# Two-layer mixer: top-k attention and gated linear attention, then gated recurrence

A Trainium2 kernel in raw Bass, and a series of changes to it. Each change is traced through the code, then its result is given.

The kernel runs one sequence of 1024 tokens through an even layer, which joins top-k masked attention with gated linear attention, and an odd layer with a gated linear recurrence. Each engine has its own instruction stream, and counted semaphores order every hand-over between them. The attention part walks 33 steps of up to two units, where a unit is one head of a pair and one block of 128 queries; head 1 runs one step behind head 0. For each unit the tensor engine forms logits in `ps`, the vector engine masks them and takes the maximum, the scalar engine exponentiates, and the tensor engine transposes the probabilities in turns of up to four blocks and accumulates their product with `v` in bank 7, from which `attended` writes the scaled result to `a_nat`. The projection of the next pair is cut into parts that the tensor engine issues between those turns.

## The inputs

The reference program's inputs, by name, type and shape:

~~~text
x: float32 [1, 1024, 1024]
rel_bias: float32 [32, 8]
pre_norm: float32 [2, 1024]
post_norm: float32 [2, 1024]
even_w_in: float32 [1, 1024, 4184]
even_gate_w2: float32 [1, 16, 256]
even_gate_b2: float32 [1, 256]
even_w_out: float32 [1, 1024, 1024]
odd_w_in: float32 [1, 1024, 2048]
odd_conv_w: float32 [1, 4, 1024]
odd_conv_b: float32 [1, 1024]
odd_w_a: float32 [1, 4, 256, 256]
odd_b_a: float32 [1, 1024]
odd_w_x: float32 [1, 4, 256, 256]
odd_b_x: float32 [1, 1024]
odd_lambda: float32 [1, 1024]
odd_w_out: float32 [1, 1024, 1024]
~~~

## The kernel

This version passes the check below. Parts that the changes do not touch are left out, as marked.

~~~python
from contextlib import ExitStack, contextmanager
from itertools import zip_longest
import numpy as np
import concourse.bass as bass
from concourse import mybir
F32 = mybir.dt.float32
F32R = mybir.dt.float32r
BF16 = mybir.dt.bfloat16
I32 = mybir.dt.int32
ALU = mybir.AluOpType
ACT = mybir.ActivationFunctionType
P = 128
T = 1024
D = 1024
NT = T // P
KD = D // P
HALF = 512
A_HEADS, A_DIM = 8, 64
PAIRS = A_HEADS // 2
TOPK = 256
B_HEADS, B_KEY, B_VAL = 4, 64, 128
CHUNK = 64
NCH = T // CHUNK
RANK = 16
BUCKETS, MAX_DIST = 32, 128
NEAR = 2 * P
LRU_BLOCKS = 4
EPS = 1e-6
LRU_C = 8.0
NEG = -3.0e38
AQ, AK, AV, AG = 0, 512, 1024, 1536
IQ, IK, BQ, BV, BG, BLR = 2048, 2560, 2632, 3144, 3656, 4168
IW_BLR_AT = 96
QBS = list(range(TOPK // P, NT))
GROUPS = ([2, 5, 7], [3, 4, 6])
COL = {qb: n for n, qb in enumerate(GROUPS[0] + GROUPS[1])}
BITS = 31
LOGIT_SCALE = (A_DIM ** -0.5, 1.0)
def pieces(w):
    return (1, w) if w <= HALF else (2, w // 2)
class Tally:
    def __init__(self, sem):
        self.sem, self.n = sem, 0
    def __call__(self, ins, by=1):
        ins.then_inc(self.sem, by)
        self.n = self.n + by
        return ins
@contextmanager
def rounds(eng, count, *per_round):
    bases = [t.n for t, _ in per_round]
    with eng.Fori(0, count) as i:
        for (t, step), base in zip(per_round, bases):
            t.n = base + i * step
        yield i
    for (t, step), base in zip(per_round, bases):
        t.n = base + count * step
def build(nc, x, rel_bias, pre_norm, post_norm, even_w_in, even_gate_w2, gate_b2, even_w_out,
          odd_w_in, odd_channels, odd_w_a, odd_w_x, odd_w_out, near_buckets, out):
    ctx = ExitStack()
    KB = 1024
    BASE = 16512
    R0, R1, R2, R3 = BASE, BASE + 64 * KB, BASE + 128 * KB, BASE + 168 * KB
    R4 = R3 + 39424
    def at(name, shape, dt, offset):
        return nc.alloc_sbuf_tensor_at(name, shape, dt, offset=offset)
    def dram(name, shape):
        return nc.dram_tensor(name, shape, F32).ap()
    def sem(name):
        return ctx.enter_context(nc.semaphore(name))
# ... lines 70 to 105 left out
    score16 = at("score16", [P, o1], BF16, R3 + (o1 + 3 * P) * 4 + 4 * KB)
    v = at("v", [P, NT, A_HEADS * A_DIM], F32, R3 + (o1 + 3 * P) * 4 + 4 * KB)
    def score_of(qb):
        return score[:, sc_off[qb]:sc_off[qb] + (qb + 1) * P]
    def mask_of(qb):
        return score_of(qb) if qb in QBS else low_mask[:, qb * P:(2 * qb + 1) * P]
# ... lines 112 to 115 left out
    SM = R1 + 40 * KB + 256
# ... lines 117 to 142 left out
    prob = at("prob", [P, 4, T], F32, R1 + 32 * KB)
    pT = at("pT", [P, 2, HALF], F32, R1 + 48 * KB)
    near = at("near", [P, 4, NEAR], F32, R1 + 52 * KB)
    a_nat = at("a_nat", [P, NT, A_HEADS * A_DIM], F32, R1)
    mixT = at("mixT", [P, KD, T], F32, R1 + 16 * KB)
    g_back = at("g_back", [P, NT, B_HEADS * B_VAL], F32, R3)
# ... lines 149 to 189 left out
    ps = ctx.enter_context(nc.psum_tensor("ps", [P, 8, HALF], F32))
# ... lines 191 to 196 left out
    def row(a):
        return bass.AP(tensor=a.tensor, offset=a.offset, ap=[[0, P], [1, D]])
    C_BQK, C_BV, C_AG, C_BG, C_AV, C_PAIR, C_WOE, C_ODD, C_WOO = 4, 8, 12, 16, 20, 24, 32, 40, 56
    def dst_slot(c):
        return c % 2 if C_AV <= c < C_WOE else c % 4
    Q_IQ, Q_MIX, Q_IW, Q_BQK, Q_BV, Q_AG, Q_BG, Q_GATE, Q_AV, Q_PAIR = 0, 8, 10, 11, 19, 35, 43, 51, 55, 71
# ... lines 203 to 221 left out
    ik_twice = sem("ik_twice")
    sc_full, relu_done, acc_done, diag_done, upper_done = (sem(n) for n in ("sc_full", "relu_done", "acc_done", "diag_done", "upper_done"))
    mask_ready, mask_low, near_base = sem("mask_ready"), sem("mask_low"), sem("near_base")
    gate_out = [sem("gate_out0"), sem("gate_out1")]
    w2_in = sem("w2_in")
    gla_const, ln_ready, cum_ready, exp_ready, decs_ready = (sem(n) for n in ("gla_const", "ln_ready", "cum_ready", "exp_ready", "decs_ready"))
    kn_full, kn_ready, att_full, att_ready, u_full, st_ready, o_full, o_out, gla_norm, gla_scaled = (
        sem(n) for n in ("kn_full", "kn_ready", "att_full", "att_ready", "u_full", "st_ready", "o_full", "o_out", "gla_norm", "gla_scaled"))
    gla_root, upper_used = sem("gla_root"), sem("upper_used")
    gla_out = [sem("gla_out0"), sem("gla_out1")]
    near_in = [sem(f"near_in{i}") for i in range(4)]
    near_ready = sem("near_ready")
    s_full, s_masked, max_ready, exp_done = ([sem(f"{n}{e}") for e in range(2)] for n in ("s_full", "s_masked", "max_ready", "exp_done"))
    turn_full, turn_out, pv_done, out_done = sem("turn_full"), sem("turn_out"), sem("pv_done"), sem("out_done")
    gt_in = [sem("gt_in0"), sem("gt_in1")]
    g_back_in, sig_done, silu_done, mixT_full, mix_done = (sem(n) for n in ("g_back_in", "sig_done", "silu_done", "mixT_full", "mix_done"))
    row_in, units_begun = sem("row_in"), sem("units_begun")
    ms_hi, ms_lo, mix_full, post_rms, post_done, x1_ready = (sem(n) for n in ("ms_hi", "ms_lo", "mix_full", "post_rms", "post_done", "x1_ready"))
    x1_in, x1_out = [sem("x1_in0"), sem("x1_in1")], [sem("x1_out0"), sem("x1_out1")]
    rms1_ready, h1_ready, h1_turned, h1h_done, h1l_done = (sem(n) for n in ("rms1_ready", "h1_ready", "h1_turned", "h1h_done", "h1l_done"))
    par_in, lam_1, lam_3 = sem("par_in"), sem("lam_1"), sem("lam_3")
    gw_in, gw_hi, gw_lo, gw_used = sem("gw_in"), sem("gw_hi"), sem("gw_lo"), sem("gw_used")
    xr_ready, conv_done, xch_done, xcl_done = sem("xr_ready"), sem("conv_done"), sem("xch_done"), sem("xcl_done")
    odd_full, xr_pad, sgg_done, silu_g_done = sem("odd_full"), sem("xr_pad"), sem("sgg_done"), sem("silu_g_done")
    gate_full, gate_sig, decay_done, tanh_done, ratio_done, mult_done, y_done = (
        sem(n) for n in ("gate_full", "gate_sig", "decay_done", "tanh_done", "ratio_done", "mult_done", "y_done"))
    x2_in, o2_out = [sem("x2_in0"), sem("x2_in1")], [sem("o2_out0"), sem("o2_out1")]
    ys_hi, ys_lo, mix2_full, post2_rms, post2_done, x2_ready = (sem(n) for n in ("ys_hi", "ys_lo", "mix2_full", "post2_rms", "post2_done", "x2_ready"))
    dve_step, act_step, pool_step, pe_step = sem("dve_step"), sem("act_step"), sem("pool_step"), sem("pe_step")
    S_BANK = [2, 4]
    IX_BANK = [2, 4, 6]
    TURN_BANK = [1, 6]
    def PAIR_BANK(p, f):
        return (0, 7)[f % 2] if p == 0 else 0
    def keys(qb):
        return max(NEAR, (qb + 1) * P)
    NW = PAIRS * NT
    STEPS = NW + 1
    UNITS, TURNS, units_at, turns_of = [], [], [], []
    for a in range(STEPS):
        units_at.append([])
        for e in range(2):
            if 0 <= a - e < NW:
                p, qb = divmod(a - e, NT)
                units_at[-1].append(len(UNITS))
                turns_of.append([])
                for first in range(0, qb + 1, 4):
                    turns_of[-1].append(len(TURNS))
                    TURNS.append((len(UNITS), first, min(4, qb + 1 - first)))
                UNITS.append((p, e, qb))
    NU, NG = len(UNITS), len(TURNS)
    def nth(u):
        p, e, qb = UNITS[u]
        return p * NT + qb
    def turns_at(a):
        return [g for u in units_at[a] for g in turns_of[u]] if 0 <= a < STEPS else []
    def unit_of(n, e):
        return UNITS.index((n // NT, e, n % NT))
    def buffer_of(u):
        p, e, qb = UNITS[u]
        return (nth(u) + e) % 2 * 2 + e
    def filler(a):
        p, i = divmod(a, NT)
        return [(p + 1, (2 * i + n) // 4, (2 * i + n) % 4) for n in range(2)] if p + 1 < PAIRS else []
    block = ctx.enter_context(nc.Block())
    @block.sync
    def _(sp):
        def load_raw(c):
            if c >= 2:
                sp.wait_ge(w_lo, c - 1)
            starts = {0: IQ, C_BQK: BQ, C_BV: BV, C_AG: AG, C_BG: BG, C_AV: AV}
            if c < C_PAIR:
                at_col = starts[c // 4 * 4] + c % 4 * P
                src = w_even[:, :, at_col:at_col + P]
            elif c < C_WOE:
                at_col = (AQ, AK)[c % 2] + (c - C_PAIR) // 2 * P
                src = w_even[:, :, at_col:at_col + P]
            elif c < C_ODD or c >= C_WOO:
                k = c - (C_WOE if c < C_ODD else C_WOO)
                w = even_w_out if c < C_ODD else odd_w_out
                sp.dma_start(raw_row[:, c % 2, :], w[0, k * P:(k + 1) * P, :]).then_inc(raw_in[c % 2], 16)
                return
            else:
                n, j = divmod(c - C_ODD, 4)
                at_col = j // 2 * D + (2 * n + j % 2) * P
                src = w_odd[:, :, at_col:at_col + P]
            sp.dma_start(raw[:, c % 2, :, :], src).then_inc(raw_in[c % 2], 16)
        def load_x(t):
            if t >= 2:
                sp.wait_ge(h_ready, t - 1)
            sp.dma_start(xt0[:, t % 2, :], x[0, t * P:(t + 1) * P, :]).then_inc(x_in[t % 2], 16)
        sp.dma_start(wpre0[:, :], row(pre_norm[0])).then_inc(small_in, 16)
        load_x(0)
        load_x(1)
        load_raw(0)
        load_raw(1)
        for t in range(2, NT):
            load_x(t)
        sp.dma_start(rawm[:, :, 0:BQ - IK], w_even[:, :, IK:BQ]).then_inc(mixed_in, 16)
        sp.dma_start(rawm[:, :, IW_BLR_AT:IW_BLR_AT + RANK], w_even[:, :, BLR:BLR + RANK]).then_inc(mixed_in, 16)
        sp.wait_ge(bias_row, 1)
        sp.dma_start(bias_d, brow[:, :].unsqueeze(1).to_broadcast([A_HEADS, P, 3 * P])).then_inc(bias_out, 16)
        for c in range(4):
            load_raw(c + 2)
        sp.wait_ge(proj_free, Q_IW)
        sp.dma_start(ikH[64:P, :].bitcast(F32), ikH[0:64, :].bitcast(F32)).then_inc(ik_twice, 16)
        sp.dma_start(ikL[64:P, :].bitcast(F32), ikL[0:64, :].bitcast(F32)).then_inc(ik_twice, 16)
        sp.wait_ge(mixed_lo, 1)
        sp.dma_start(w2[IW_BLR_AT:IW_BLR_AT + RANK, :, :], even_gate_w2[0].rearrange("r (a c) -> r a c", a=2)).then_inc(w2_in, 16)
        for c in range(6, C_AG + 3):
            load_raw(c)
        for c in range(C_AG, C_AV):
            for hf in range(2):
# ... lines 335 to 346 left out
        def load_near(p):
            for e in range(2):
                if p >= 2:
                    sp.wait_ge(near_ready, UNITS.index((p - 2, e, NT - 1)) + 1)
                sp.dma_start(near[:, p % 2 * 2 + e, :], bass.AP(tensor=bias_d.tensor, offset=(2 * p + e) * P * 3 * P + P - 1,
                                                                ap=[[3 * P - 1, P], [1, NEAR]])).then_inc(near_in[p % 2 * 2 + e], 16)
# ... lines 353 to 366 left out
        load_raw(C_ODD + 1)
        sp.wait_ge(out_done, NU)
        sp.dma_start(g_back[:, :, :], gla_d.rearrange("(t p) n -> p t n", p=P)).then_inc(g_back_in, 16)
        sp.dma_start(wpost[:, :], row(post_norm[0])).then_inc(row_in, 16)
# ... lines 371 to 376 left out
        for t in range(NT + 2):
            if t < NT:
# ... lines 379 to 381 left out
                sp.dma_start(xt1[:, t % 2, :], x[0, t * P:(t + 1) * P, :]).then_inc(x1_in[t % 2], 16)
            if t >= 1 and t - 1 < NT:
                u = t - 1
                sp.wait_ge(x1_ready, u + 1)
# ... lines 386 to 389 left out
        def load_gates(n):
            for g, w in enumerate((odd_w_a, odd_w_x)):
                sp.dma_start(gw_raw[:, g, :, :], w[0, n].rearrange("(k p) e -> p k e", p=P)).then_inc(gw_in, 16)
        load_gates(0)
# ... lines 394 to 414 left out
    def _(pool):
# ... lines 416 to 437 left out
        low(5)
        for n, qb in enumerate(QBS):
            pool.wait_ge(acc_done, A_HEADS * (n + 1))
            diag = score_of(qb)[:, qb * P:(qb + 1) * P]
# ... lines 442 to 489 left out
        def near_bias(u):
            p, e, qb = UNITS[u]
            w = min(NEAR, (qb + 1) * P)
            pool.wait_ge(near_in[p % 2 * 2 + e], 16 * (p // 2 + 1))
            if e:
                pool.wait_ge(s_masked[0], nth(u) + 1)
            elif p:
                pool.wait_ge(s_masked[1], nth(u) - NT + 1)
            dst = mask_of(qb)[:, (qb + 1) * P - w:]
            pool.tensor_tensor(dst, nearm[:, qb, NEAR - w:NEAR], near[:, p % 2 * 2 + e, NEAR - w:NEAR], ALU.add).then_inc(near_ready, 1)
        low(C_PAIR + 2)
        near_bias(0)
        for a in range(1, STEPS):
            for u in units_at[a]:
                near_bias(u)
            p, i = divmod(a, NT)
            if a == 1:
                low(C_PAIR + 3)
            if i == 6 and p + 2 < PAIRS:
                low(C_PAIR + 2 * p + 4)
            if i == 1 and 1 <= p < PAIRS - 1:
                low(C_PAIR + 2 * p + 3)
            if 25 <= a < 33:
# ... lines 513 to 524 left out
        def low_odd(c, s):
            pool.wait_ge(w_hi, c + 1)
            pool.tensor_tensor(wL[:, s, :, :], raw[:, s % 2, :, :], wH[:, s, :, :].bitcast(F32), ALU.subtract).then_inc(w_lo, 1)
        def low_gates(n):
            pool.wait_ge(gw_hi, n + 1)
            pool.tensor_tensor(gwL[:, :, :, :], gw_raw[:, :, :, :], gwH[:, :, :, :].bitcast(F32), ALU.subtract).then_inc(gw_lo, 1)
        def odd_weights(n, last):
            low_odd(C_ODD + 4 * n + 2, 2)
            low_odd(C_ODD + 4 * n + 3, 3)
            low_gates(n)
            if not last:
                low_odd(C_ODD + 4 * n + 4, 0)
                low_odd(C_ODD + 4 * n + 5, 1)
# ... lines 538 to 549 left out
    def _(act):
# ... lines 551 to 564 left out
        def own(ins):
            steps(ins)
            act.wait_ge(act_step, steps.n)
        def square(t, tile, ss, junk):
            own(act.activation(junk[:, :], tile, ACT.Square, accum_out=ss[:, t:t + 1]))
        def root(t, ss, done):
            act.activation(rms[:, t:t + 1], ss[:, t:t + 1], ACT.Sqrt, bias=epst, scale=1.0 / D).then_inc(done, 1)
# ... lines 572 to 575 left out
        def norm0(t):
            act.wait_ge(x_in[t % 2], 16 * (t // 2 + 1))
            square(t, xt0[:, t % 2, :], ssq, junk0)
            root(t, ssq, rms_ready)
# ... lines 580 to 656 left out
        def av_out(s, t):
            q = Q_AV + NT * s + t
            act.wait_ge(proj_full, q + 1)
            act.activation(v[:, t, s * NEAR:(s + 1) * NEAR], ps[:, q % 2, 0:NEAR], ACT.Copy).then_inc(proj_free, 1)
# ... lines 661 to 704 left out
        def split_pair(p, f):
            hf, j = divmod(f, 2)
            act.wait_ge(proj_full, Q_PAIR + 4 * p + f + 1)
            if p >= 2:
                act.wait_ge(s_full[1], NT * (p - 1))
            act.activation(qkH[p % 2][:, j, hf * HALF:(hf + 1) * HALF], ps[:, PAIR_BANK(p, f), :], ACT.Copy,
                           scale=LOGIT_SCALE[j]).then_inc(proj_high, 1)
        def high_pair(c):
            act.wait_ge(raw_in[c % 2], 16 * (c // 2 + 1))
            act.wait_ge(proj_full, Q_PAIR + 4 * ((c - C_PAIR) // 2 - 1) + 3 + c % 2)
            act.activation(wH[:, c % 2, :, :], raw[:, c % 2, :, :], ACT.Copy).then_inc(w_hi, 1)
        def exponent(u):
            p, e, qb = UNITS[u]
            i, w = buffer_of(u), (qb + 1) * P
            act.wait_ge(max_ready[e], nth(u) + 1)
            act.activation(prob[:, i, 0:w], prob[:, i, 0:w], ACT.Exp, bias=nmx[:, i:i + 1],
                           accum_out=lsum[:, i:i + 1]).then_inc(exp_done[e], 1)
        def copy_turned(g):
            m = TURNS[g][2]
            act.wait_ge(turn_full, g + 1)
            if g >= 2:
                act.wait_ge(pv_done, g - 1)
            act.activation(pT[:, g % 2, 0:m * P], ps[:, TURN_BANK[g % 2], 0:m * P], ACT.Copy).then_inc(turn_out, 1)
        for f in range(4):
            split_pair(0, f)
            if f >= 2:
                high_pair(C_PAIR + f)
        for a in range(STEPS + 1):
            p, i = divmod(a, NT)
            if a >= 2 and a % 2 == 0 and (a - 2) // NT + 1 < PAIRS:
                split_pair((a - 2) // NT + 1, (a - 2) % NT // 2)
            before = [turns_of[u] for u in units_at[a - 1]] if a else []
            now = units_at[a] if a < STEPS else []
            for n in range(2):
                if n < len(before):
                    for g in before[n]:
                        copy_turned(g)
                if n < len(now):
                    exponent(now[n])
            if i == 6 and p + 2 < PAIRS:
                high_pair(C_PAIR + 2 * p + 4)
            if i == 0 and 1 <= p < PAIRS - 1:
                high_pair(C_PAIR + 2 * p + 3)
            if 25 <= a < 33:
# ... lines 749 to 757 left out
        def split_mix(t):
            if t >= 2:
                act.wait_ge(mix_full, t - 1)
            act.activation(msH[:, t % 2, :, :], mixT[:, :, t * P:(t + 1) * P], ACT.Copy).then_inc(ms_hi, 1)
# ... lines 762 to 780 left out
        def high_odd(c, s, n):
            act.wait_ge(odd_full, 3 + 2 * (c - C_ODD - 2))
            act.activation(wH[:, s, :, :], raw[:, s % 2, :, :], ACT.Copy).then_inc(w_hi, 1)
        def gates_of(n, j):
            J = 2 * n + j
# ... lines 786 to 794 left out
        def root_of(n, j):
            act.wait_ge(ratio_done, 2 * n + j + 1)
            act.activation(t_r[:, :], t_t[:, :], ACT.Sqrt).then_inc(mult_done, 1)
        def xr_of(n, j):
            for hf in range(2):
                act.wait_ge(odd_full, 5 + 8 * n + 2 * j + hf + 1)
                act.wait_ge(conv_done, 1 + 2 * n + j)
                act.activation(xr[:, 3 + hf * HALF:3 + (hf + 1) * HALF], ps[:, hf, :], ACT.Copy).then_inc(xr_ready, 1)
        def xch_of(n, j):
            act.wait_ge(gate_full, 1 + 4 * n)
            act.wait_ge(conv_done, 1 + 2 * n + j + 1)
            act.activation(xcH[:, j, :], xc[:, j, :], ACT.Copy).then_inc(xch_done, 1)
        def second_weights(n):
            for m in (2, 3):
                act.wait_ge(raw_in[m % 2], 16 * (2 * n + C_ODD // 2 + 2))
                high_odd(C_ODD + 4 * n + m, m, n)
        def gate_weights(n):
            act.wait_ge(gw_in, 32 * n + 32)
            act.wait_ge(gate_full, 1 + 4 * n)
            act.activation(gwH[:, :, :, :], gw_raw[:, :, :, :], ACT.Copy).then_inc(gw_hi, 1)
        def next_weights(n, j):
            act.wait_ge(raw_in[j], 16 * (2 * n + C_ODD // 2 + 3))
            high_odd(C_ODD + 4 * n + 4 + j, j, n)
        def silu_of(n, j):
            act.wait_ge(y_done, 2 * n + j + 1)
            for hf in range(2):
                act.wait_ge(odd_full, 5 + 8 * n + 4 + 2 * j + hf + 1)
                act.activation(silu_g[:, j, hf * HALF:(hf + 1) * HALF], ps[:, hf, :], ACT.Sigmoid).then_inc(sgg_done, 1)
# ... lines 823 to 866 left out
        def split_y(t):
            if t >= 2:
                act.wait_ge(mix2_full, t - 1)
            act.activation(ysH[:, t % 2, :, :], y[:, :, t * P:(t + 1) * P], ACT.Copy).then_inc(ys_hi, 1)
# ... lines 871 to 880 left out
    def _(dve):
        steps = Tally(dve_step)
        def own(ins):
            steps(ins)
            dve.wait_ge(dve_step, steps.n)
# ... lines 886 to 913 left out
        dve.wait_ge(proj_full, Q_IW + 1)
        dve.tensor_scalar(wq[:, :, :].rearrange("p t h -> p (t h)"), ps[:, Q_IW % 2, 0:NT * A_HEADS], float(np.float32(8 ** -0.5)), A_DIM ** -0.5,
                          ALU.mult, ALU.mult).then_inc(proj_free, 1)
        dve.wait_ge(proj_free, Q_IW + 1)
# ... lines 918 to 935 left out
        def count(qb, threshold, op, dst, upper=False):
            j = COL[qb]
            src = score16[:, sc_off[qb]:sc_off[qb] + (qb + 1) * P] if upper else score_of(qb)
            return steps(dve.tensor_scalar(junk1[:, j % 3, 0:(qb + 1) * P], src, threshold, None, op, ALU.add,
                                           accum_out=dst[:, j:j + 1]))
# ... lines 941 to 946 left out
        def settle(g, i, more):
            cols = slice(3 * g, 3 * g + 3)
            own(dve.tensor_scalar(rej[:, cols], cnt[:, cols], float(TOPK), bitf[:, i], ALU.is_lt, ALU.mult))
            if more:
                own(dve.scalar_tensor_tensor(cand[:, cols], cand[:, cols], bit_i[:, i], rej[:, cols],
                                             ALU.bitwise_xor, ALU.bitwise_xor))
            else:
                own(dve.tensor_tensor(cand[:, cols], cand[:, cols], rej[:, cols], ALU.bitwise_xor))
        dve.wait_ge(upper_done, len(QBS))
        for g in range(2):
            for qb in GROUPS[g]:
                count(qb, cand_f[:, COL[qb]:COL[qb] + 1], ALU.is_ge, cnt, True)
            dve.wait_ge(dve_step, steps.n)
        for first, end, upper in ((0, BITS - 1 - 16, True), (BITS - 1 - 16, BITS - 1, False)):
            with rounds(dve, end - first, (steps, 10)) as i:
                for g in range(2):
                    settle(g, bass.ds(i + first, 1), True)
                    for qb in GROUPS[g]:
                        count(qb, cand_f[:, COL[qb]:COL[qb] + 1], ALU.is_ge, cnt, upper)
# ... lines 966 to 975 left out
        def make_mask(qb):
            w, j = (qb + 1) * P, COL[qb]
            th = cand_f[:, j:j + 1]
            own(dve.tensor_scalar(eqt[:, 0:w], score_of(qb), th, None, ALU.is_equal))
            own(dve.tensor_tensor_scan(rank[:, 0:w], ones_bf[:, 0:w], eqt[:, 0:w], 0.0, ALU.mult, ALU.add))
            own(dve.scalar_tensor_tensor(rank[:, 0:w], rank[:, 0:w], need[:, j:j + 1], eqt[:, 0:w], ALU.is_le, ALU.mult))
            own(dve.scalar_tensor_tensor(rank[:, 0:w], score_of(qb), th, rank[:, 0:w], ALU.is_gt, ALU.add))
            dve.tensor_scalar(mask_of(qb), rank[:, 0:w], -1.0, -NEG, ALU.add, ALU.mult).then_inc(mask_ready, 1)
# ... lines 984 to 1003 left out
        def norm_of(t):
            dve.wait_ge(gla_root, t + 1)
            four = slice(t * B_HEADS, (t + 1) * B_HEADS)
            dve.reciprocal(grstd[:, four], grms[:, four]).then_inc(gla_norm, 1)
# ... lines 1008 to 1023 left out
                    for e in range(2):
                        rows = slice(64 * e, 64 * e + 64)
                        ins = dve.scalar_tensor_tensor(state[rows, (c + 1) % 4, pr, :], state[rows, c % 4, pr, :],
                                                       decay[rows, pr, c:c + 1],
                                                       ps[rows, 6 + c % 2, pr * 2 * B_VAL + e * B_VAL:pr * 2 * B_VAL + (e + 1) * B_VAL],
                                                       ALU.mult, ALU.add)
                ins.then_inc(st_ready, 1)
            if t < len(QBS):
                make_mask(QBS[t])
            if t >= 2:
                norm_of(t - 2)
        norm_of(NT - 2)
        norm_of(NT - 1)
        dve.wait_ge(lam_1, 1)
        own(dve.tensor_scalar(lam_p, lam_e, 2.0, None, ALU.add))
        own(dve.reciprocal(lam_p, lam_p))
        own(dve.tensor_tensor(lam_e, lam_e, lam_p, ALU.mult))
        own(dve.tensor_tensor(lam_z, lam_e, lam_e, ALU.mult))
        own(dve.tensor_scalar(lam_p, lam_z, 1.0 / 17, 1.0 / 15, ALU.mult, ALU.add))
        for d in (13, 11, 9, 7, 5, 3, 1):
            own(dve.tensor_tensor(lam_p, lam_p, lam_z, ALU.mult))
            own(dve.tensor_scalar(lam_p, lam_p, 1.0 / d, None, ALU.add))
        own(dve.scalar_tensor_tensor(lam_p, lam_p, 2.0, lam_e, ALU.mult, ALU.mult))
        own(dve.tensor_scalar(lam_n, lam, -1.0, 0.0, ALU.mult, ALU.max))
        own(dve.tensor_tensor(lam_p, lam_p, lam_n, ALU.add))
        own(dve.tensor_scalar(lam_n, lam_p, -LRU_C, None, ALU.mult))
        dve.tensor_scalar(lam_p, lam_p, LRU_C, None, ALU.mult).then_inc(lam_3, 1)
        def low_pair_result(p, f):
            hf, j = divmod(f, 2)
            cols = slice(hf * HALF, (hf + 1) * HALF)
            dve.wait_ge(proj_high, Q_IW + 4 * p + f + 1)
            dve.scalar_tensor_tensor(qkL[p % 2][:, j, cols], ps[:, PAIR_BANK(p, f), :], LOGIT_SCALE[j], qkH[p % 2][:, j, cols].bitcast(F32),
                                     ALU.mult, ALU.subtract).then_inc(proj_free, 1)
        def masked(u):
            p, e, qb = UNITS[u]
            i, w = buffer_of(u), (qb + 1) * P
            banks, wb = pieces(w)
            b = S_BANK[e]
            dve.wait_ge(s_full[e], nth(u) + 1)
            dve.wait_ge(near_ready, u + 1)
            if nth(u) >= 2:
                dve.wait_ge(turn_full, turns_of[unit_of(nth(u) - 2, e)][-1] + 1)
            dve.tensor_tensor_reduce(out=prob[:, i, 0:w].rearrange("p (b w) -> p b w", b=banks),
                                     in0=ps[:, b:b + banks, 0:wb],
                                     in1=mask_of(qb).rearrange("p (b w) -> p b w", b=banks),
                                     scale=1.0, scalar=NEG, op0=ALU.add, op1=ALU.max,
                                     accum_out=mx[:, i:i + 1]).then_inc(s_masked[e], 1)
            dve.wait_ge(s_masked[e], nth(u) + 1)
            dve.tensor_scalar(nmx[:, i:i + 1], mx[:, i:i + 1], -1.0, None, ALU.mult).then_inc(max_ready[e], 1)
        def inverse(u):
            e, i = UNITS[u][1], buffer_of(u)
            dve.wait_ge(exp_done[e], nth(u) + 1)
            own(dve.reciprocal(rl[:, i:i + 1], lsum[:, i:i + 1]))
        def attended(u):
            p, e, qb = UNITS[u]
            i = buffer_of(u)
            dve.wait_ge(pv_done, turns_of[u][-1] + 1)
            cols = slice((2 * p + e) * A_DIM, (2 * p + e + 1) * A_DIM)
            dve.tensor_scalar(a_nat[:, qb, cols], ps[:, 7, e * A_DIM:(e + 1) * A_DIM],
                              rl[:, i:i + 1], None, ALU.mult).then_inc(out_done, 1)
        for f in range(4):
            low_pair_result(0, f)
        for hf in range(2):
            dve.wait_ge(gla_out[hf], 8 * NT)
        for a in range(STEPS + 2):
            n0, n1 = a, a - 1
            if n0 < NW:
                masked(unit_of(n0, 0))
            if 0 <= n0 - 1 < NW:
                inverse(unit_of(n0 - 1, 0))
            if 0 <= n1 - 2 < NW:
                attended(unit_of(n1 - 2, 1))
            if 0 <= n1 < NW:
                masked(unit_of(n1, 1))
            if 0 <= n1 - 1 < NW:
                inverse(unit_of(n1 - 1, 1))
            if 0 <= n0 - 1 < NW:
                attended(unit_of(n0 - 1, 0))
            if a >= 2 and a % 2 == 0 and (a - 2) // NT + 1 < PAIRS:
                low_pair_result((a - 2) // NT + 1, (a - 2) % NT // 2)
        for k in range(KD):
            dve.wait_ge(mixT_full, k + 1)
            dve.wait_ge(silu_done, k + 1)
            b = S_BANK[k % 2]
            dve.tensor_tensor(mixT[:, k, :].rearrange("p (b w) -> p b w", b=2), ps[:, b:b + 2, :],
                              sg[:, k % 2, :].rearrange("p (b w) -> p b w", b=2), ALU.mult).then_inc(mix_done, 1)
        dve.wait_ge(row_in, 32)
        def after(t, full_rms, xt, tmp, x_in_sems, posts, xs, wait_out=None):
            b = S_BANK[t % 2]
            dve.wait_ge(full_rms, t + 1)
            own(dve.reciprocal(rstd[:, t:t + 1], rms[:, t:t + 1]))
            if wait_out is not None:
                wait_out()
            dve.scalar_tensor_tensor(tmp[:, t % 2, :].rearrange("p (b w) -> p b w", b=2), ps[:, b:b + 2, :], rstd[:, t:t + 1],
                                     wpost[:, :].rearrange("p (b w) -> p b w", b=2), ALU.mult, ALU.mult).then_inc(posts, 1)
            dve.wait_ge(posts, t + 1)
            dve.wait_ge(x_in_sems[t % 2], 16 * (t // 2 + 1))
            dst = xt if wait_out is None else tmp
            dve.tensor_tensor(dst[:, t % 2, :], xt[:, t % 2, :], tmp[:, t % 2, :], ALU.add).then_inc(xs, 1)
        for t in range(NT + 1):
            if t < NT:
                after(t, post_rms, xt1, tmp1, x1_in, post_done, x1_ready)
                dve.wait_ge(rms1_ready, t + 1)
                own(dve.reciprocal(rstd[:, t:t + 1], rms[:, t:t + 1]))
                if t >= 2:
                    dve.wait_ge(h1_turned, t - 1)
                dve.scalar_tensor_tensor(hn1[:, t % 2, :], xt1[:, t % 2, :], rstd[:, t:t + 1], wpre1[:, :],
                                         ALU.mult, ALU.mult).then_inc(h1_ready, 1)
            if t:
                u = t - 1
                dve.wait_ge(h1h_done, u + 1)
                toks = slice(u * P, (u + 1) * P)
                for i in range(2):
                    ins = dve.tensor_tensor(h1L[i][:, :, toks], ps[:, 6 + i, :].rearrange("p (k n) -> p k n", n=P),
                                            h1H[:, 4 * i:4 * i + 4, toks].bitcast(F32), ALU.subtract)
                ins.then_inc(h1l_done, 1)
        dve.memset(xr[:, 0:3], 0.0).then_inc(xr_pad, 1)
        dve.wait_ge(mix_full, NT)
        def convolve(n, j):
            J = bass.ds(2 * n + j, 1)
            dve.wait_ge(xr_ready, 4 * n + 2 * j + 2)
            own(dve.tensor_scalar(xc[:, j, :], xr[:, 0:T], conv_w[:, J, 0], conv_b[:, J], ALU.mult, ALU.add))
            for i in range(1, 4):
                ins = dve.scalar_tensor_tensor(xc[:, j, :], xr[:, i:i + T], conv_w[:, J, i], xc[:, j, :], ALU.mult, ALU.add)
                if i < 3:
                    own(ins)
                else:
                    ins.then_inc(conv_done, 1)
        def split_and_silu(n):
            for j in range(2):
                dve.wait_ge(xch_done, 2 * n + j + 1)
                dve.tensor_tensor(xcL[:, j, :], xc[:, j, :], xcH[:, j, :].bitcast(F32), ALU.subtract).then_inc(xcl_done, 1)
            for j in range(2):
                for hf in range(2):
# ... lines 1158 to 1184 left out
            def stored():
                if t >= 2:
                    dve.wait_ge(o2_out[t % 2], 16 * (t // 2))
            after(t, post2_rms, xt2, tmp2, x2_in, post2_done, x2_ready, stored)
    @block.tensor
    def _(pe):
        steps = Tally(pe_step)
        def own(ins):
            steps(ins)
            pe.wait_ge(pe_step, steps.n)
        def three(dst, lhs, rhs, k, nk):
            (lH, lL), (rH, rL) = lhs, rhs
            pe.matmul(dst, lH, rH, start=k == 0, stop=False)
            pe.matmul(dst, lH, rL, start=False, stop=False)
            return pe.matmul(dst, lL, rH, start=False, stop=k == nk - 1)
        def weights_first(bank, weights, hf, xs=(lambda k: hH[:, k, :], lambda k: hL[:, k, :]), ks=range(KD)):
            cols = slice(hf * HALF, (hf + 1) * HALF)
            for k in ks:
                last = three(ps[:, bank, :], [w[:, k, :] for w in weights], [h(k)[:, cols] for h in xs], k, KD)
            return last
        def column_chunk(c, s, q, parity):
            pe.wait_ge(w_lo, c + 1)
            for hf in range(2):
                pe.wait_ge(proj_free, q + hf - 1)
                weights_first((parity + hf) % 2, (wH[:, s], wL[:, s]), hf).then_inc(proj_full, 1)
# ... lines 1210 to 1213 left out
        def turn_h(t, src, first_bank, full):
            for k in range(KD):
                last = pe.transpose(ps[:, first_bank + k // 4, k % 4 * P:(k % 4 + 1) * P], src[:, t % 2, k * P:(k + 1) * P], ident[:, :])
            last.then_inc(full, 1)
# ... lines 1218 to 1250 left out
        def side_by_side(products):
            last = [None, None]
            for pair in zip_longest(*products):
                for e, ins in enumerate(pair):
                    if ins is not None:
                        last[e] = ins
            return last
# ... lines 1258 to 1324 left out
            if t:
                u = t - 1
                pe.wait_ge(att_ready, u + 1)
                pe.wait_ge(st_ready, 2 * u + 1)
                if u >= 2:
                    pe.wait_ge(o_out, u - 1)
                for h in (0, 2, 1, 3):
                    cols = slice(h * B_VAL, (h + 1) * B_VAL)
                    rows = slice(h % 2 * 64, h % 2 * 64 + 64)
                    for cc in range(2):
                        c = 2 * u + cc
                        out_rows = slice(cc * CHUNK, (cc + 1) * CHUNK)
                        pe.matmul(ps[out_rows, 4 + u % 2, cols],
                                  bqk[rows, h // 2, c * CHUNK:(c + 1) * CHUNK], state[rows, c % 4, h // 2, :],
                                  start=True, stop=False)
                    last = pe.matmul(ps[:, 4 + u % 2, cols], att[:, u % 2, h, :], bv[:, u, cols], start=False, stop=True)
                    if h == 2:
                        own(last)
                last.then_inc(o_full, 1)
        def pair_part(p, f, part):
            hf, j = divmod(f, 2)
            if part == 0:
                pe.wait_ge(w_lo, C_PAIR + 2 * p + j + 1)
                back = 2 if p == 0 else 1
                pe.wait_ge(proj_free, Q_PAIR + 4 * p + f + 1 - back)
            last = weights_first(PAIR_BANK(p, f), (wH[:, j], wL[:, j]), hf, ks=range(2 * part, 2 * part + 2))
            if part == 3:
                last.then_inc(proj_full, 1)
        def head_logits(a):
            products = [iter(()), iter(())]
            for u in units_at[a]:
                p, e, qb = UNITS[u]
                pe.wait_ge(proj_free, Q_PAIR + 4 * p + (2 if qb < NT // 2 else 4))
                if nth(u):
                    pe.wait_ge(s_masked[e], nth(u))
                toks = slice(qb * P, (qb + 1) * P)
                h, l = qkH[p % 2], qkL[p % 2]
                products[e] = head_product(e, S_BANK[e], keys(qb), (h[:, 0, toks], l[:, 0, toks]), (h[:, 1, :], l[:, 1, :]))
            for e, ins in enumerate(side_by_side(products)):
                if ins is not None:
                    ins.then_inc(s_full[e], 1)
        def turn(g):
            u, first, m = TURNS[g]
            p, e, qb = UNITS[u]
            if first == 0:
                pe.wait_ge(exp_done[e], nth(u) + 1)
            if g >= 2:
                pe.wait_ge(turn_out, g - 1)
            for i in range(m):
                last = pe.transpose(ps[:, TURN_BANK[g % 2], i * P:(i + 1) * P],
                                    prob[:, buffer_of(u), (first + i) * P:(first + i + 1) * P], ident[:, :])
            last.then_inc(turn_full, 1)
        def weigh(g):
            u, first, m = TURNS[g]
            p, e, qb = UNITS[u]
            pe.wait_ge(turn_out, g + 1)
            if first == 0 and u:
                pe.wait_ge(out_done, u)
            for i in range(m):
                kb = first + i
                last = pe.matmul(ps[:, 7, 0:P], pT[:, g % 2, i * P:(i + 1) * P], v[:, kb, p * P:(p + 1) * P],
                                 start=kb == 0, stop=kb == qb)
            last.then_inc(pv_done, 1)
        for f in range(4):
            for part in range(4):
                pair_part(0, f, part)
        pe.wait_ge(proj_free, Q_PAIR + 4)
        for a in range(STEPS + 1):
            if a < STEPS:
                head_logits(a)
            parts = filler(a)
            for g in turns_at(a - 1):
                turn(g)
                if g:
                    weigh(g - 1)
                if parts and UNITS[TURNS[g][0]][1]:
                    pair_part(*parts.pop(0))
            for part in parts:
                pair_part(*part)
        weigh(NG - 1)
        pe.wait_ge(out_done, NU)
        for k in range(KD):
            if k == KD // 2:
                pe.wait_ge(g_back_in, 16)
            if k >= 2:
                pe.wait_ge(mix_done, k - 1)
            src = a_nat if k < KD // 2 else g_back
            kk = k % (KD // 2)
            for t in range(NT):
                last = pe.transpose(ps[:, S_BANK[k % 2] + t // 4, t % 4 * P:(t % 4 + 1) * P], src[:, t, kk * P:(kk + 1) * P], ident[:, :])
            last.then_inc(mixT_full, 1)
        pe.wait_ge(mix_done, KD)
        pe.wait_ge(w_lo, C_ODD)
        def out_tile(t, s, mh, ml, woh, wol, lo_done, freed, full):
            pe.wait_ge(lo_done, t + 1)
            if freed is not None:
                pe.wait_ge(freed, t - 1)
            for hf in range(2):
                cols = slice(hf * HALF, (hf + 1) * HALF)
                for k in range(KD):
                    last = three(ps[:, S_BANK[s] + hf, :], (mh[:, s, k, :], ml[:, s, k, :]), (woh[:, k, cols], wol[:, k, cols]), k, KD)
            last.then_inc(full, 1)
        def turn_h1(t, s):
            pe.wait_ge(h1_ready, t + 1)
            if not (isinstance(t, int) and t == 0):
                pe.wait_ge(h1l_done, t)
            for k in range(KD):
                last = pe.transpose(ps[:, 6 + k // 4, k % 4 * P:(k % 4 + 1) * P], hn1[:, s, k * P:(k + 1) * P], ident[:, :])
            last.then_inc(h1_turned, 1)
        even = (msH, msL, woH, woL, ms_lo)
        out_tile(0, 0, *even, None, mix_full)
        out_tile(1, 1, *even, None, mix_full)
        turn_h1(0, 0)
        with rounds(pe, (NT - 2) // 2) as i:
            for s in range(2):
                out_tile(2 * i + s + 2, s, *even, post_done, mix_full)
                turn_h1(2 * i + s + 1, 1 - s)
        turn_h1(NT - 1, 1)
        pe.sem_inc(odd_full, 5)
        pe.wait_ge(post_done, NT)
        pe.wait_ge(h1l_done, NT)
        with rounds(pe, LRU_BLOCKS) as n:
            for m in range(4):
                pe.wait_ge(w_lo, C_ODD + 4 * n + m + 1)
                for hf in range(2):
                    if m in (1, 2):
                        pe.wait_ge(xr_ready, 4 * n + 2 * m - 2 + hf + 1)
                    else:
                        pe.wait_ge(silu_g_done, 4 * n + (1 if m == 0 else 3) + hf)
                    weights_first(hf, (wH[:, m], wL[:, m]), hf, xs=(lambda k: h1H[:, k, :], lambda k: h1L[k // 4][:, k % 4, :])).then_inc(odd_full, 1)
            pe.wait_ge(xcl_done, 2 * n + 2)
            pe.wait_ge(gw_lo, n + 1)
# ... lines 1457 to 1477 left out
_WHOLE = ["x", "rel_bias", "pre_norm", "post_norm", "even_w_in", "even_gate_w2", "even_w_out", "odd_w_in",
# ... lines 1479 to 1481 left out
    def columns(a):
        a = np.asarray(a)
        return np.moveaxis(a.reshape(*a.shape[:-1], -1, P), (-1, -2), (0, 1)).reshape(P, -1)
# ... lines 1485 to 1502 left out
def kernel(**inputs):
# ... lines 1504 to 1508 left out
    for name, a in arrays.items():
        feeds[f"in_{name}"] = a
        args[name] = nc.dram_tensor(f"in_{name}", a.shape, mybir.dt.from_np(a.dtype), kind="ExternalInput").ap()
    args["out"] = nc.dram_tensor("out_0", (1, T, D), F32, kind="ExternalOutput").ap()
# ... lines 1513 to 1516 left out
~~~

## The check

Each version is built for the chip and then run in the instruction-level simulator with its race detector on. The run must end, and the outputs must be finite and agree with the reference within bounds. A version can fail by a data race (a PSUM bank conflict among them), a semaphore race, a deadlock, NaN or inf, wrong values, a read of memory that it has not written, or a refusal by the build. The simulator fills memory that was never written with NaN and refuses most reads of bytes that still belong to an earlier tile.

## Change 1, to the kernel above

~~~diff
--- before.py
+++ after.py
@@ -275,6 +275,8 @@
         return p * NT + qb
     def turns_at(a):
         return [g for u in units_at[a] for g in turns_of[u]] if 0 <= a < STEPS else []
+    def step_of(u):
+        return nth(u) + UNITS[u][1]
     def unit_of(n, e):
         return UNITS.index((n // NT, e, n % NT))
     def buffer_of(u):
@@ -1089,16 +1091,12 @@
             n0, n1 = a, a - 1
             if n0 < NW:
                 masked(unit_of(n0, 0))
-            if 0 <= n0 - 1 < NW:
-                inverse(unit_of(n0 - 1, 0))
-            if 0 <= n1 - 2 < NW:
-                attended(unit_of(n1 - 2, 1))
+            for u in units_at[a - 2] if a >= 2 else ():
+                attended(u)
             if 0 <= n1 < NW:
                 masked(unit_of(n1, 1))
-            if 0 <= n1 - 1 < NW:
-                inverse(unit_of(n1 - 1, 1))
-            if 0 <= n0 - 1 < NW:
-                attended(unit_of(n0 - 1, 0))
+            for u in units_at[a - 1] if 1 <= a <= STEPS else ():
+                inverse(u)
             if a >= 2 and a % 2 == 0 and (a - 2) // NT + 1 < PAIRS:
                 low_pair_result((a - 2) // NT + 1, (a - 2) % NT // 2)
         for k in range(KD):
@@ -1378,8 +1376,9 @@
             u, first, m = TURNS[g]
             p, e, qb = UNITS[u]
             pe.wait_ge(turn_out, g + 1)
-            if first == 0 and u:
-                pe.wait_ge(out_done, u)
+            before = units_at[step_of(u) - 1][-1] + 1 if step_of(u) else 0
+            if first == 0 and u == before and u:
+                pe.wait_ge(out_done, before)
             for i in range(m):
                 kb = first + i
                 last = pe.matmul(ps[:, 7, 0:P], pT[:, g % 2, i * P:(i + 1) * P], v[:, kb, p * P:(p + 1) * P],
@@ -1393,11 +1392,11 @@
             if a < STEPS:
                 head_logits(a)
             parts = filler(a)
-            for g in turns_at(a - 1):
+            for n, g in enumerate(turns_at(a - 1)):
                 turn(g)
                 if g:
                     weigh(g - 1)
-                if parts and UNITS[TURNS[g][0]][1]:
+                if n == 0 and parts:
                     pair_part(*parts.pop(0))
             for part in parts:
                 pair_part(*part)
~~~

The change groups `attended` and `inverse` by whole steps in the vector loop, makes `weigh` wait on `out_done` once per step, and issues a filler part after each step's first turn. Two things are to be checked: whether the `lsum` and `rl` slots last until `inverse` and `attended` read them, and whether `ps[:, 7, 0:P]` holds each head's result until its `attended` has read it.

`buffer_of(u)` is `(nth(u) + e) % 2 * 2 + e`, so a slot is fixed by step parity and head, and returns two steps later. A unit of step s is masked in vector iteration s, inverted in s + 1 and attended in s + 2. The next `exponent` on its `lsum` slot needs `masked` of iteration s + 2, behind the completed reciprocal. The next `inverse` on its `rl` slot is in iteration s + 3. Both slots last.

`units_at[1]` is units 1 and 2, with turns 1 and 2. For unit 2 `before` is 1, so `u == before` is false and `weigh(2)` waits only for `turn_out` 3. `attended(1)` waits for `pv_done` 2, which `weigh(1)` supplies. No semaphore orders the write of `ps[:, 7, 0:P]` in `weigh(2)` against the bank 7 read in `attended(1)`. The Trainium skill's page "PSUM — Partial Sum Buffer" forbids TensorE and VectorE on one bank and quadrant together, and here they can meet. That matmul also overwrites all 128 columns, unit 1's included.

Verdict: it fails with a data race.

Result: the version failed with a data race.

~~~text
PsumBankConflict: PSUM bank conflict (core 0): DVE READ(ps) and the earlier PE WRITE(ps) both use PSUM bank 7, partitions 0-31, and nothing orders them: the earlier instruction is PE instruction #2241 and engine DVE is only synchronized with PE instructions through #2236. Two engines may not access one 2048-byte PSUM bank within the same 32-partition quadrant at the same time, reads included and whether or not their bytes overlap (here partitions 0-127 on PE and 0-127 on DVE): the bank is one single-ported RAM per partition and the hardware does not arbitrate. On trn2 the NEFF runs to completion and NRT reports TRAINIUM_NC_ERROR_TYPE_PSUM_COLLISION (NRT_EXEC_COMPLETED_WITH_ERR, code 1004), a colliding read can return corrupted data and a colliding Activation or DVE write is mostly dropped; measured for every pairing of a PE write, an Activation read or write and a DVE read or write in one block, clean across quadrants and across banks. Order the two with a semaphore wait, or put them on different banks. (neuron-cc's scheduler fences such pairs, in a pass concourse does not run; Tile serializes the accesses to each PSUM bank.)
[cut]
~~~

## Change 2, to the kernel above

~~~diff
--- before.py
+++ after.py
@@ -275,6 +275,8 @@
         return p * NT + qb
     def turns_at(a):
         return [g for u in units_at[a] for g in turns_of[u]] if 0 <= a < STEPS else []
+    def step_of(u):
+        return nth(u) + UNITS[u][1]
     def unit_of(n, e):
         return UNITS.index((n // NT, e, n % NT))
     def buffer_of(u):
@@ -1077,9 +1079,9 @@
         def attended(u):
             p, e, qb = UNITS[u]
             i = buffer_of(u)
-            dve.wait_ge(pv_done, turns_of[u][-1] + 1)
+            dve.wait_ge(pv_done, turns_at(step_of(u))[-1] + 1)
             cols = slice((2 * p + e) * A_DIM, (2 * p + e + 1) * A_DIM)
-            dve.tensor_scalar(a_nat[:, qb, cols], ps[:, 7, e * A_DIM:(e + 1) * A_DIM],
+            dve.tensor_scalar(a_nat[:, qb, cols], ps[:, 7, e * (P + A_DIM):e * (P + A_DIM) + A_DIM],
                               rl[:, i:i + 1], None, ALU.mult).then_inc(out_done, 1)
         for f in range(4):
             low_pair_result(0, f)
@@ -1378,11 +1380,12 @@
             u, first, m = TURNS[g]
             p, e, qb = UNITS[u]
             pe.wait_ge(turn_out, g + 1)
-            if first == 0 and u:
-                pe.wait_ge(out_done, u)
+            before = units_at[step_of(u) - 1][-1] + 1 if step_of(u) else 0
+            if first == 0 and u == before and u:
+                pe.wait_ge(out_done, before)
             for i in range(m):
                 kb = first + i
-                last = pe.matmul(ps[:, 7, 0:P], pT[:, g % 2, i * P:(i + 1) * P], v[:, kb, p * P:(p + 1) * P],
+                last = pe.matmul(ps[:, 7, e * P:(e + 1) * P], pT[:, g % 2, i * P:(i + 1) * P], v[:, kb, p * P:(p + 1) * P],
                                  start=kb == 0, stop=kb == qb)
             last.then_inc(pv_done, 1)
         for f in range(4):
@@ -1393,11 +1396,11 @@
             if a < STEPS:
                 head_logits(a)
             parts = filler(a)
-            for g in turns_at(a - 1):
+            for n, g in enumerate(turns_at(a - 1)):
                 turn(g)
                 if g:
                     weigh(g - 1)
-                if parts and UNITS[TURNS[g][0]][1]:
+                if n == 0 and parts:
                     pair_part(*parts.pop(0))
             for part in parts:
                 pair_part(*part)
~~~

The change gives each head its own columns of bank 7, makes `weigh` and `attended` wait per step, and issues a filler part after each step's first turn. Two things are to be checked: whether the columns `attended` reads are those `weigh` writes for that head, and whether the `pv_done` wait in `attended` and the `proj_free` wait in `pair_part` can always both be met.

`weigh` multiplies by `v[:, kb, p * P:(p + 1) * P]`, the pair's two heads at 64 columns each, and writes columns 0 to 127 for head 0 and 128 to 255 for head 1. `attended` starts at `e * (P + A_DIM)`, so it reads 0 to 63 and 192 to 255. Each head finds its own values under its own probabilities.

The vector loop is untouched: iteration 2 runs `attended(unit_of(n0 - 1, 0))`, which is unit 1, before `low_pair_result(1, 0)`. Unit 1 is in step 1, whose turns are 1 and 2, so it waits for `pv_done` 3 and needs `weigh(2)`. The tensor loop issues `weigh(2)` in iteration 3, after `turn(3)`. In iteration 2 it issues `turn(1)`, `weigh(0)` and then `pair_part(1, 1, 0)`, which waits for `proj_free` at `Q_PAIR + 5`, that is 76. The pair 0 results end at 75, and `low_pair_result(1, 0)` makes the next increment. The vector engine waits for `weigh(2)`, and the tensor engine, standing before it, waits for the vector engine. The circle is closed.

Verdict: it deadlocks.

Result: the version deadlocked.

~~~text
DeadlockException: Deadlock detected!
simulate(): machine quiescent with 21 timeline(s) still parked — deadlock:
  Core 0: DVE waits for PE, PE waits for DVE.
  The program has branches, so an instruction said to be still to come may never run.
  Core 0: DVE is stuck at I-3
~~~

## Change 3, to the kernel above

~~~diff
--- before.py
+++ after.py
@@ -275,6 +275,8 @@
         return p * NT + qb
     def turns_at(a):
         return [g for u in units_at[a] for g in turns_of[u]] if 0 <= a < STEPS else []
+    def step_of(u):
+        return nth(u) + UNITS[u][1]
     def unit_of(n, e):
         return UNITS.index((n // NT, e, n % NT))
     def buffer_of(u):
@@ -1077,9 +1079,9 @@
         def attended(u):
             p, e, qb = UNITS[u]
             i = buffer_of(u)
-            dve.wait_ge(pv_done, turns_of[u][-1] + 1)
+            dve.wait_ge(pv_done, turns_at(step_of(u))[-1] + 1)
             cols = slice((2 * p + e) * A_DIM, (2 * p + e + 1) * A_DIM)
-            dve.tensor_scalar(a_nat[:, qb, cols], ps[:, 7, e * A_DIM:(e + 1) * A_DIM],
+            dve.tensor_scalar(a_nat[:, qb, cols], ps[:, 7, e * (P + A_DIM):e * (P + A_DIM) + A_DIM],
                               rl[:, i:i + 1], None, ALU.mult).then_inc(out_done, 1)
         for f in range(4):
             low_pair_result(0, f)
@@ -1089,16 +1091,12 @@
             n0, n1 = a, a - 1
             if n0 < NW:
                 masked(unit_of(n0, 0))
-            if 0 <= n0 - 1 < NW:
-                inverse(unit_of(n0 - 1, 0))
-            if 0 <= n1 - 2 < NW:
-                attended(unit_of(n1 - 2, 1))
+            for u in units_at[a - 2] if a >= 2 else ():
+                attended(u)
             if 0 <= n1 < NW:
                 masked(unit_of(n1, 1))
-            if 0 <= n1 - 1 < NW:
-                inverse(unit_of(n1 - 1, 1))
-            if 0 <= n0 - 1 < NW:
-                attended(unit_of(n0 - 1, 0))
+            for u in units_at[a - 1] if 1 <= a <= STEPS else ():
+                inverse(u)
             if a >= 2 and a % 2 == 0 and (a - 2) // NT + 1 < PAIRS:
                 low_pair_result((a - 2) // NT + 1, (a - 2) % NT // 2)
         for k in range(KD):
@@ -1378,11 +1376,12 @@
             u, first, m = TURNS[g]
             p, e, qb = UNITS[u]
             pe.wait_ge(turn_out, g + 1)
-            if first == 0 and u:
-                pe.wait_ge(out_done, u)
+            before = units_at[step_of(u) - 1][-1] + 1 if step_of(u) else 0
+            if first == 0 and u == before and u:
+                pe.wait_ge(out_done, before)
             for i in range(m):
                 kb = first + i
-                last = pe.matmul(ps[:, 7, 0:P], pT[:, g % 2, i * P:(i + 1) * P], v[:, kb, p * P:(p + 1) * P],
+                last = pe.matmul(ps[:, 7, e * P:(e + 1) * P], pT[:, g % 2, i * P:(i + 1) * P], v[:, kb, p * P:(p + 1) * P],
                                  start=kb == 0, stop=kb == qb)
             last.then_inc(pv_done, 1)
         for f in range(4):
@@ -1393,7 +1392,7 @@
             if a < STEPS:
                 head_logits(a)
             parts = filler(a)
-            for g in turns_at(a - 1):
+            for n, g in enumerate(turns_at(a - 1)):
                 turn(g)
                 if g:
                     weigh(g - 1)
~~~

The change gives each head its own columns of bank 7, groups `attended` and `inverse` by step, makes the waits per step, and numbers the turn loop. Two things are to be checked: whether every `out_done` and `pv_done` wait can be met in the new vector order, and whether the second head's `start=kb == 0` leaves the first head's finished columns intact for `attended`.

Tensor iteration a issues `head_logits(a)`, the first turn of step a - 1, and then `weigh` of the last turn of step a - 2. Vector iteration a runs `masked(unit_of(n0, 0))`, which needs those logits, and then `attended` for step a - 2, which needs that `weigh`. Only afterwards does the first `weigh` of step a - 1 wait for `out_done`. At a = 3, `attended(1)` and `attended(2)` wait for `pv_done` 3 from `weigh(2)`, and `weigh(3)` then waits for `out_done` 3. The first filler part of an even iteration a, from 2 on, waits for `low_pair_result` at the end of vector iteration a, behind `inverse` of step a - 1, which needs only `exp_done`. Every wait can be met.

`weigh` runs in turn order, so head 0 reaches `kb == qb` before head 1 issues `kb == 0`. The Trainium skill's page "PSUM — Partial Sum Buffer" states that such a start clears the bank's written bits and leaves its data. Head 0 adds nothing more, its columns 0 to 127 are disjoint from 128 to 255, and the next step's write waits for both reads.

Verdict: it passes the check.

Result: the version passed the check.

## Change 4, to the kernel above

This one passes the check and is taken as given; a later change starts from it.

~~~diff
--- before.py
+++ after.py
@@ -1393,7 +1393,7 @@
             if a < STEPS:
                 head_logits(a)
             parts = filler(a)
-            for g in turns_at(a - 1):
+            for n, g in enumerate(turns_at(a - 1)):
                 turn(g)
                 if g:
                     weigh(g - 1)
~~~

## Change 5, on top of change 3

~~~diff
--- before.py
+++ after.py
@@ -1381,7 +1381,7 @@
                 pe.wait_ge(out_done, before)
             for i in range(m):
                 kb = first + i
-                last = pe.matmul(ps[:, 7, e * P:(e + 1) * P], pT[:, g % 2, i * P:(i + 1) * P], v[:, kb, p * P:(p + 1) * P],
+                last = pe.matmul(ps[:, 7, 0:P], pT[:, g % 2, i * P:(i + 1) * P], v[:, kb, p * P:(p + 1) * P],
                                  start=kb == 0, stop=kb == qb)
             last.then_inc(pv_done, 1)
         for f in range(4):
@@ -1396,7 +1396,7 @@
                 turn(g)
                 if g:
                     weigh(g - 1)
-                if parts and UNITS[TURNS[g][0]][1]:
+                if n == 0 and parts:
                     pair_part(*parts.pop(0))
             for part in parts:
                 pair_part(*part)
~~~

The change makes `weigh` write both heads to `ps[:, 7, 0:P]` and issues a filler part after each step's first turn, leaving `attended` unchanged. Two things are to be checked: whether the columns of bank 7 that `attended` reads hold that head's product at that time, and whether the earlier `proj_free` wait in `pair_part` can be met before the step's remaining turns.

`attended` reads from `e * (P + A_DIM)`: columns 0 to 63 for head 0 and 192 to 255 for head 1, once `pv_done` has counted every turn of the step. `weigh` now writes columns 0 to 127 for both heads. In step 1 `weigh(1)` leaves unit 1's product there, and `weigh(2)`, with `start=kb == 0`, replaces all 128 columns before `attended(1)` may read. Head 0 therefore takes its values under unit 2's probabilities, for another query block. No `weigh` writes columns 192 to 255. They keep what `pair_part` for pair 0, `f` 3, left in bank 7, a finite key projection, and every head 1 unit reads that. The waits order each access, so nothing races, but the attention output is wrong.

The earlier part is met. In even iteration a it waits for `low_pair_result` at the end of vector iteration a. The `attended` calls there need the `weigh` just issued, and `masked` and `inverse` need `head_logits(a)` and `exp_done`, not the remaining turns.

Verdict: it gives wrong values.

Result: the version gave wrong values.

~~~text
output 0 (1, 1024, 1024): relative error 1.970e-01 (under 2e-2 is asked for); farthest at (0, 0, 703): 2.7228283882141113 for -3.3554694652557373
~~~

## Change 6, on top of change 4

~~~diff
--- before.py
+++ after.py
@@ -1089,16 +1089,12 @@
             n0, n1 = a, a - 1
             if n0 < NW:
                 masked(unit_of(n0, 0))
-            if 0 <= n0 - 1 < NW:
-                inverse(unit_of(n0 - 1, 0))
-            if 0 <= n1 - 2 < NW:
-                attended(unit_of(n1 - 2, 1))
+            for u in units_at[a - 2] if a >= 2 else ():
+                attended(u)
             if 0 <= n1 < NW:
                 masked(unit_of(n1, 1))
-            if 0 <= n1 - 1 < NW:
-                inverse(unit_of(n1 - 1, 1))
-            if 0 <= n0 - 1 < NW:
-                attended(unit_of(n0 - 1, 0))
+            for u in units_at[a - 1] if 1 <= a <= STEPS else ():
+                inverse(u)
             if a >= 2 and a % 2 == 0 and (a - 2) // NT + 1 < PAIRS:
                 low_pair_result((a - 2) // NT + 1, (a - 2) % NT // 2)
         for k in range(KD):
~~~

The change reorders the vector loop so that `attended` handles both units of step `a - 2` and `inverse` both units of step `a - 1`. Two things are to be checked: whether the per-unit `out_done` wait in `weigh` can be met before the tensor engine reaches the `head_logits` that the vector engine's `masked` needs, and whether `rl` keeps each reciprocal until `attended` reads it.

`weigh` on the first turn of unit u waits for `out_done` u, so every earlier unit must have been attended. Step 5 holds unit 9 with turns 10 and 11, and unit 10, head 1 of query block 4, with turns 12 and 13. Tensor iteration 6 issues `turn(13)` and then `weigh(12)`, which waits for `out_done` 10. Vector iteration 6 attends units 7 and 8, which brings the count to 9. Unit 9 is attended in iteration 7, behind `masked(unit_of(n0, 0))`, which waits for `s_full[0]` at 8. That increment belongs to `head_logits(7)`, in tensor iteration 7, behind `weigh(12)`. Neither engine can move. Earlier second units have a single turn, weighed only after the following `head_logits`, so unit 10 is the first to block.

A slot of `rl` is chosen by step parity and head. `inverse` fills it in iteration s + 1, `attended` reads it in s + 2, and the next write to it is in s + 3. That place holds, but the run does not end.

Verdict: it deadlocks.

Result: the version deadlocked.

~~~text
DeadlockException: Deadlock detected!
simulate(): machine quiescent with 34 timeline(s) still parked — deadlock:
  core 0 I-1603: parked on SemWait { wait: SyncWait { sync_type: semaphore, id: 167, ant_name: Some("turn_full"), wait_mode: sem_ge_imm, wait_value: Some(15), wait_reg: None }, receive_overhead_ns: 4 }
  core 0 I-295: parked on SemWait { wait: SyncWait { sync_type: semaphore, id: 158, ant_name: Some("near_ready"), wait_mode: sem_ge_imm, wait_value: Some(17), wait_reg: None }, receive_overhead_ns: 0 }
  core 0 I-3281: parked on SemWait { wait: SyncWait { sync_type: semaphore, id: 159, ant_name: Some("s_full0"), wait_mode: sem_ge_imm, wait_value: Some(8), wait_reg: None }, receive_overhead_ns: 11 }
[cut]
~~~
